# A change to a kernel

A Trainium2 kernel in raw Bass. Each change is traced through the code before it is run; then its result is given, and at the end why.

## The inputs

From the reference program:

~~~python
D_MODEL = 1024
BATCH = 1
SEQ = 256
DEPTH = 1
DEC_BATCH = 1
DEC_SEQ = 512
PAST_LEN = 128
GRID_W = 64
N_MEM = 256
ATT_HEADS = 8
ATT_KV_HEADS = 2
HEAD_DIM = 64
ATT_WIDTH = ATT_HEADS * HEAD_DIM
KV_WIDTH = ATT_KV_HEADS * HEAD_DIM
Q_BLOCK = 128
ROPE_THETA = 10000.0
ROPE_AXIS_DIM = HEAD_DIM // 2
CONV_WIDTH = D_MODEL - ATT_WIDTH
CONV_KSIZE = 31
MIX_WIDTH = ATT_WIDTH + CONV_WIDTH
IN_WIDTH = ATT_WIDTH + 2 * KV_WIDTH + 2 * CONV_WIDTH
MEM_HEADS = 4
MEM_HEAD_DIM = D_MODEL // MEM_HEADS
N_GROUPS = 4
EXPERTS_PER_GROUP = 8
N_EXPERTS = N_GROUPS * EXPERTS_PER_GROUP
TOP_K = 2
D_EXPERT = 256
LN_EPS = 1e-5
RMS_EPS = 1e-6
DEEPNORM_ALPHA = (2.0 * DEPTH) ** 0.25
DEEPNORM_BETA = (8.0 * DEPTH) ** -0.25
kernel_name = 'hybrid_bidir_encoder_gqa_conformer_hmoe'
~~~

The reference program's inputs, by name, type and shape:

~~~text
x_prompt: float32 [1, 256, 1024]
x_sample: float32 [1, 512, 1024]
mem_prompt: float32 [1, 256, 1024]
mem_sample: float32 [1, 256, 1024]
ln_in_g: float32 [1024]
ln_in_b: float32 [1024]
ln_mem_g: float32 [1024]
ln_mem_b: float32 [1024]
w_in: float32 [1, 1024, 1792]
q_norm_g: float32 [1, 64]
k_norm_g: float32 [1, 64]
conv_w: float32 [1, 31, 512]
conv_b: float32 [1, 512]
conv_ln_g: float32 [1, 512]
conv_ln_b: float32 [1, 512]
w_mix_out: float32 [1, 1024, 1024]
ln1_g: float32 [1, 1024]
ln1_b: float32 [1, 1024]
w_cq: float32 [1, 1024, 1024]
w_ck: float32 [1, 1024, 1024]
w_cv: float32 [1, 1024, 1024]
w_co: float32 [1, 1024, 1024]
ln2_g: float32 [1, 1024]
ln2_b: float32 [1, 1024]
w_router_g: float32 [1, 1024, 4]
b_router_g: float32 [1, 4]
w_router_e: float32 [1, 4, 1024, 8]
b_router_e: float32 [1, 4, 8]
w_e_gate: float32 [1, 32, 1024, 256]
w_e_up: float32 [1, 32, 1024, 256]
w_e_down: float32 [1, 32, 256, 1024]
ln3_g: float32 [1, 1024]
ln3_b: float32 [1, 1024]
~~~

## The kernel

This version passes the check below. Parts that the changes do not touch are left out, as marked.

~~~python
from contextlib import ExitStack
import concourse.bass as bass
from concourse import mybir
F32 = mybir.dt.float32
BF16 = mybir.dt.bfloat16
I32 = mybir.dt.int32
U32 = mybir.dt.uint32
ALU = mybir.AluOpType
ACT = mybir.ActivationFunctionType
AX = mybir.AxisListType
P = 128
D = 1024
KC = D // P
SEQS = ((0, 256), (256, 512))
T = sum(n for _, n in SEQS)
NT = T // P
TILES = [(s, i) for s, (t0, n) in enumerate(SEQS) for i in range(t0 // P, (t0 + n) // P)]
HEADS, KV_HEADS, HD = 8, 2, 64
PAIRS = HEADS // KV_HEADS
NQK = HEADS + KV_HEADS
CONV, TAPS = 512, 31
# ... lines 22 to 25 left out
CONV_AT = tuple(t0 + 2 * PAD * s for s, (t0, n) in enumerate(SEQS))
# ... lines 27 to 30 left out
NE = GROUPS * EPG
FE = 256
NR = GROUPS + NE
LN_EPS, RMS_EPS = 1e-5, 1e-6
ALPHA = 2.0 ** 0.25
# ... lines 36 to 43 stand in the diff
ABSENT = 4096
SLOT = KC * 512
def weight_slabs(w_in, w_mix, w_ck, w_cv, w_cq, w_co):
# ... lines 47 to 52 left out
def self_units():
    out, n = [], 0
    for s, (t0, length) in enumerate(SEQS):
        for pair in range(PAIRS):
            for i in range(length // P):
                for half in range(KV_HEADS):
                    out.append((n, s, pair + PAIRS * half, i, length))
            n += 1
    return out
def cross_units():
    out, n = [], 0
    for s, (t0, length) in enumerate(SEQS):
        for h in range(MHEADS):
            for i in range(length // P):
                out.append((n, s, h, i, N_MEM))
            n += 1
    return out
SELF, CROSS = self_units(), cross_units()
QKV_ORDER = [("q", 0), ("q", 1), ("kv", 0), ("kv", 1)] + [(what, i) for i in range(2, NT) for what in ("q", "kv")]
# ... lines 72 to 84 left out
FIN_SUM = {2: 4, 3: 0, 4: 6, 5: 2}
CO_WEIGHTS_AT = {10: 0, 12: 1, 14: 2, 16: 3}
TH = T // 2
# ... lines 88 to 100 stand in the diff
    assert pos == NE and sorted(ranks) == list(range(NE - FIXED))
    return blocks, ranks
EXPERT_BLOCKS, RANK_AT = expert_blocks()
# ... lines 104 to 110 stand in the diff
    down_at = {j: 4 * j + 7 for j in range(NSB)}
    late = [(gu_at[LAST_BLOCK[n - GU_SLOTS]], 0, n, "gu") for n in range(GU_SLOTS, NE)]
    late += [(down_at[LAST_BLOCK[n - D_SLOTS]], 1, n, "d") for n in range(D_SLOTS, NE)]
    return [(what, n) for _, _, n, what in sorted(late)]
def plan_banks():
    place, used, turn = {}, [0] * 8, {}
    def take(kind, key):
        banks = {"mm": (0, 1, 2, 3), "tr": (4, 5), "pv": (6, 7), "first": (4, 5, 6, 7)}[kind]
        b = banks[turn.get(kind, 0) % len(banks)]
        turn[kind] = turn.get(kind, 0) + 1
        place[key] = (b, used[b])
        used[b] += 1
    for i in range(NT):
        for j in range(2):
            take("first", ("hT", 0, i, j))
# ... lines 126 to 132 left out
    for what, i in QKV_ORDER:
        take("mm", (what, i))
    turn["mm"] += turn["mm"] % 2
    for key in ("qT", "kT"):
# ... lines 137 to 142 left out
    for k in range(STEPS + 3):
# ... lines 144 to 151 left out
        for i in QKT_AT.get(k, ()):
            qk(i)
        for n in CK_AT.get(k, ()):
            if n % 2 == 0:
                take("pv", ("ck", n // 2))
        if MIX_AT.get(k, 1) % 2 == 0:
            take("pv", ("mix", *divmod(MIX_AT[k] // 2, 2)))
        for what, at in (("mean", MEAN_AT), ("var", VAR_AT)):
            if k == at:
                take("mm", (what, 0))
                take("mm", (what, 1))
# ... lines 163 to 176 left out
    for u in range(len(CROSS)):
        take("mm", ("xS", u))
        take("tr", ("xT", u))
# ... lines 180 to 191 left out
    take("pv", "route")
    for key in ("rank", "count", "counts", "order", "caps"):
        take("mm", key)
# ... lines 195 to 201 stand in the diff
def encoder(nc, x, mem, w_slabs, lnp, ln_cols, rope_cos, rope_sin, q_gain, k_gain, cpar_dram, w_router, b_router,
            w_gate, w_up, w_down, y):
    place, bank_uses = plan_banks()
    slab_names = [n for n, _ in w_slabs]
# ... lines 206 to 208 left out
    with ExitStack() as ctx:
        def sb(name, shape, dt=F32):
            return ctx.enter_context(nc.sbuf_tensor(name, shape, dt))
        def sem(name):
            return ctx.enter_context(nc.semaphore(name))
        ps = ctx.enter_context(nc.psum_tensor("ps", [P, 8, 512], F32))
# ... lines 215 to 253 left out
        mx_at = [(slab_names.index(f"mix{j}") % 3) for j in range(2)]
# ... lines 255 to 259 left out
        cv_at = [(slab_names.index(f"cv{j}") % 3) for j in range(2)]
# ... lines 261 to 267 left out
        co_at = [(slab_names.index(f"co{j}") % 3) for j in range(2)]
# ... lines 269 to 276 left out
        cq_at = [(slab_names.index(f"cq{j}") % 3) for j in range(2)]
# ... lines 278 to 298 left out
        xT = [hT[:, D * (2 + n):D * (3 + n)].rearrange("p (k t) -> p k t", k=KC) for n in range(2)]
# ... lines 300 to 309 left out
        before = sb("before", [P, P])
# ... lines 311 to 326 left out
        nmax = sb("nmax", [P, 4])
        rsum = sb("rsum", [P, 4])
        rinv = sb("rinv", [P, 4])
        wr = sb("wr", [P, KC, NR])
# ... lines 331 to 337 stand in the diff
        sidx = [sb(f"sidx{n}", [P, 1], U32) for n in range(2)]
        ctl = sb("ctl", [1, 1 + 2 * LIST + NE], I32)
# ... lines 340 to 343 left out
        areas = {"early": [ring[:, 2, :], 0, SLOT], "late": [gb[:, :, :].rearrange("p a d -> p (a d)"), 0, 2 * D],
                 "fixed": [qtab[:, :, :, :].rearrange("p a b c -> p (a b c)"), 0, 512],
                 "fixed2": [ktab[:, :, :, :].rearrange("p a b c -> p (a b c)"), 0, 512]}
        def rv(*shape, of="early"):
            n, area = 1, areas[of]
            for k in shape:
                n *= k
            a = area[0][:, area[1]:area[1] + n]
            area[1] += n
            assert area[1] <= area[2]
            if len(shape) == 2:
                return a.rearrange("p (a b) -> p a b", a=shape[0])
            if len(shape) == 3:
                return a.rearrange("p (a b c) -> p a b c", a=shape[0], b=shape[1])
            return a
        lg = rv(NT, NR)
        gmx, gm2 = rv(NT), rv(NT)
        geq, G = rv(NT, GROUPS), rv(NT, GROUPS)
        esel4, esel = rv(NT, GROUPS, EPG), rv(NT, EPG)
        v1, v2, m1, m2 = rv(NT), rv(NT), rv(NT), rv(NT)
        eq, H1, e2, H2 = rv(NT, EPG), rv(NT, EPG), rv(NT, EPG), rv(NT, EPG)
        both = rv(NT * NE // 2).bitcast(BF16).rearrange("p (t e) -> p t e", t=NT)
        held = [rv(NT * 3 * NE // 2).bitcast(BF16).rearrange("p (t a e) -> p t a e", t=NT, a=3) for _ in range(2)]
        rankf = [rv(NT), rv(NT)]
        keyr, beats, at_rank, atcap = rv(NE), rv(NE), rv(NE), rv(NE)
        capB = rv(P)
        low = rv(NE)
        gsum, pgrp, ev, den = (rv(NT, of="late") for _ in range(4))
        gex = rv(NT, GROUPS, of="late")
        pick = [rv(NT, GROUPS, EPG, of="late"), rv(NT, GROUPS, EPG, of="late")]
        ranks, rkp = rv(NT, NE, of="late"), rv(NT, NE, of="late")
        capr = rv(NE, of="late")
        slotf, belowf = rv(NT, of="late"), rv(NT, of="late")
        cnt, keyc, rnk, capc, excess, blocksc, base = (rv(1, of="late") for _ in range(7))
        more = rv(BLOCKS, of="late")
        hitm = rv(BLOCKS, LIST, of="late")
        lst = rv(2 * BLOCKS * LIST, of="late")
        lstb = rv(BLOCKS * LIST, of="late")
        res = rv(1 + 2 * LIST, of="late")
        tilef = [rv(NT, 2, of="fixed"), rv(NT, 2, of="fixed")]
        desc, eiota = rv(EPG, of="fixed"), rv(NE, of="fixed")
        thr, bcol = rv(BLOCKS, of="fixed"), rv(BLOCKS, of="fixed")
# ... lines 386 to 392 stand in the diff
        first_in = sem("first_in")
        slab_in = [sem(f"slab_in{n}") for n in range(3)]
# ... lines 395 to 401 left out
        dve_step, pool_step = sem("dve_step"), sem("pool_step")
# ... lines 403 to 412 left out
        h2_stored, route_exp, route_const, route_dve = sem("h2_stored"), sem("route_exp"), sem("route_const"), sem("route_dve")
# ... lines 414 to 420 left out
        rowsT_full, rowsT_a, rowsT_d = sem("rowsT_full"), sem("rowsT_a"), sem("rowsT_d")
        gu_full, silu_done, hid_ready, down_full, yo_a, yo_d = (
            sem(n) for n in ("gu_full", "silu_done", "hid_ready", "down_full", "yo_a", "yo_d"))
        hidT_full, hidT_done = sem("hidT_full"), sem("hidT_done")
        order_ready, ranked, scratch_done = sem("order_ready"), sem("ranked"), sem("scratch_done")
        low_ready = sem("low_ready")
        hot_ready, tabs_done = sem("hot_ready"), sem("tabs_done")
        prow_in = [sem(f"prow_in{n}") for n in range(2 * NT)]
        summed = sem("summed")
        diag_ready, fin_sum = sem("diag_ready"), sem("fin_sum")
        fin_mean, fin_sq, fin_std, fin_centred, fin_out = (
# ... lines 432 to 434 left out
        def full(eng, key):
            b, n = place[key]
            eng.wait_ge(bank_full[b], n + 1)
            return ps[:, b, :]
        def was_read(eng, key):
            b, n = place[key]
# ... lines 441 to 443 left out
        def free(key):
            return bank_free[place[key][0]]
# ... lines 446 to 450 left out
        def slab_wait(eng, name):
            n = slab_names.index(name)
# ... lines 453 to 455 left out
        LN_X = list(range(NT))
# ... lines 457 to 469 left out
        def _(sp):
# ... lines 471 to 477 left out
            def load_slab(n):
# ... lines 479 to 481 left out
                dst = ring[:, n % 3, 0:KC * w.shape[1]].rearrange("p (k c) -> p k c", k=KC)
                if slab_names[n] in ("mix0", "mix1"):
                    for half in range(2):
                        sp.dma_start(dst[HD * half:HD * (half + 1), 0:PAIRS, :],
                                     w[256 * half:256 * (half + 1), :].rearrange("(k p) c -> p k c", p=HD)
                                     ).then_inc(slab_in[n % 3], 16)
                    sp.dma_start(dst[:, PAIRS:KC, :],
                                 w[512:D, :].rearrange("(k p) c -> p k c", p=P)).then_inc(slab_in[n % 3], 16)
                    return
                sp.dma_start(dst, w.rearrange("(k p) c -> p k c", p=P)).then_inc(slab_in[n % 3], 16)
# ... lines 492 to 512 left out
            sp.dma_start(wr[:, :, :], w_router).then_inc(small_in, 16)
# ... lines 514 to 530 left out
            def load_gu(b, e):
                for off, w in ((0, w_gate), (2048, w_up)):
                    sp.dma_start(wgu[b][:, off:off + 2048],
                                 w[bass.ds(e, 1)].rearrange("e (p k) f -> p (e k f)", p=P)).then_inc(wgu_in[b], 16)
            def load_d(b, e):
                sp.dma_start(wd[b], w_down[bass.ds(e, 1)].rearrange("e (p k) f -> p (e k f)", p=P)).then_inc(wd_in[b], 16)
            def expert(n):
                if n < FIXED:
                    return n
                c = 1 + 2 * LIST + RANK_AT[n - FIXED]
                return sp.value_load(ctl[0:1, c:c + 1], min_val=0, max_val=NE - 1)
# ... lines 542 to 598 left out
        def gb_wait(eng, n):
            if n in LN_1:
                eng.wait_ge(gb1_in, 32)
            else:
                eng.wait_ge(gb_in, 32 * (1 + [n in ns for ns in (LN_2, LN_3)].index(True)))
# ... lines 604 to 613 left out
        def pool_gain(pool, n):
            if n in SHORT or n in FOLD:
                return
            rows, g, _ = ln_rows(n)
            gb_wait(pool, n)
            pool.wait_ge(ln_hat, hats(n))
            nc.gpsimd.tensor_tensor(rows, rows, g, ALU.mult).then_inc(ln_gain, 1)
        def act_hat(act, n):
            if n in SHORT:
                return
            rows, _, _ = ln_rows(n)
# ... lines 625 to 627 left out
        def dve_stats(dve, n, link):
            rows, _, _ = ln_rows(n)
# ... lines 630 to 637 left out
        def dve_bias(dve, n, link):
            rows, g, b = ln_rows(n)
# ... lines 640 to 648 left out
            nc.vector.tensor_tensor(rows, rows, b, ALU.add).then_inc(ln_done, 1)
        @block.gpsimd
        def _(pool):
            steps = [0]
            def link(ins):
                steps[0] += 1
                ins.then_inc(pool_step, 1)
                pool.wait_ge(pool_step, steps[0])
# ... lines 657 to 663 left out
            g.affine_select(out=ident[:, :], in_=ident[:, :], compare_op=ALU.not_equal, fill=1.0, base=0,
                            pattern=[[-1, P]], channel_multiplier=1).then_inc(const_pool, 1)
            g.affine_select(out=before[:, :], in_=ones[:, :], compare_op=ALU.is_gt, fill=0.0, base=0,
                            pattern=[[1, P]], channel_multiplier=-1).then_inc(const_pool, 1)
            pool.wait_ge(const_pool, 6)
            g.tensor_copy(ones_h[:, :], ones[:, :]).then_inc(route_const, 1)
            g.tensor_copy(before_h[:, :], before[:, :]).then_inc(route_const, 1)
# ... lines 671 to 687 left out
            g.iota(tvals[:, :, :, 0], pattern=[[P, NT], [0, 2]], base=0, channel_multiplier=1).then_inc(const_pool, 1)
            g.iota(tvals[:, :, :, 1], pattern=[[P, NT], [T, 2]], base=0, channel_multiplier=1).then_inc(const_pool, 1)
            pool.wait_ge(const_pool, 8)
            link(g.iota(tab[:, BLOCKS * NE * 2:], pattern=[[0, 2]], base=BIG, channel_multiplier=0))
            g.iota(tinit[:, :], pattern=[[0, T * NE // P * 2]], base=BIG, channel_multiplier=0).then_inc(const_ready, 1)
# ... lines 693 to 725 left out
            for u in range(len(SELF)):
                width = SELF[u][4]
                if u % 2 == 0:
                    pool.wait_ge(inv_ready, u // 2 + 1)
                g.tensor_scalar(sprob[u % 4][:, 0:width], sprob[u % 4][:, 0:width], rinv[:, u % 4:u % 4 + 1],
                                None, ALU.mult).then_inc(prob_ready, 1)
            norms(LN_1, lag=0)
            for u in range(len(CROSS)):
                width = CROSS[u][4]
                pool.wait_ge(inv_ready, STEPS + u + 1)
                g.tensor_scalar(prob[u % 4][:, 0:width], prob[u % 4][:, 0:width], rinv[:, u % 4:u % 4 + 1],
                                None, ALU.mult).then_inc(prob_ready, 1)
            for a, st in ((desc, (-1, EPG, EPG)), (eiota, (1, NE, 0)), (thr, (C, BLOCKS, 0)),
                          (bcol, (NE, BLOCKS, -BLOCKS * NE)), (riota[1], (1, P, 0)), (riota[2], (1, P, P)),
                          (krow, (-1, NE, NE - 1))):
                g.iota(a, pattern=[[st[0], st[1]]], base=st[2], channel_multiplier=0,
# ... lines 742 to 747 stand in the diff
                   allow_small_or_imprecise_dtypes=True).then_inc(route_const, 1)
            g.iota(kcol, pattern=[[0, 1]], base=NE - 1, channel_multiplier=-1,
                   allow_small_or_imprecise_dtypes=True).then_inc(route_const, 1)
# ... lines 751 to 767 stand in the diff
                else:
                    e = expert(x)
                    g.tensor_copy(dst[:, :], tabs[:, 2 + y, bass.ds(NE * k + e, 1)]).then_inc(signal, 1)
                pool.wait_ge(signal, j + 1)
                pool.sem_inc(index_seen, 1)
            def expert(n):
                if n < FIXED:
                    return n
                c = 1 + 2 * LIST + RANK_AT[n - FIXED]
                return pool.value_load(ctl[0:1, c:c + 1], min_val=0, max_val=NE - 1)
            def rows_to(b):
                g.indirect_dma_start(xg[b], None, h2_dram, bass.IndirectOffsetOnAxis(ap=gidx[b][:, :], axis=0),
                                     bounds_check=last_token, oob_is_err=False).then_inc(rows_in[b], 16)
            def rows_from(b):
                g.indirect_dma_start(pair_dram, bass.IndirectOffsetOnAxis(ap=sidx[b][:, :], axis=0), yo[b], None,
# ... lines 783 to 788 left out
            def scatter(j):
# ... lines 790 to 792 left out
                pool.wait_ge(yo_a, j + 1)
                pool.wait_ge(yo_d, j + 1)
                rows_from(j % 2)
            def col(c):
                return tab[:, bass.ds(2 * c, 1)], tab[:, bass.ds(2 * c + 1, 1)]
            pool.wait_ge(route_dve, 5)
            for k in range(2):
                g.tensor_scalar(held[k][:, :, 0, :], pick[k].rearrange("p t g e -> p t (g e)"), ecol, None,
                                ALU.mult).then_inc(low_ready, 1)
            pool.wait_ge(h2_stored, 16 * NT)
            pool.wait_ge(tabs_done, 1)
# ... lines 804 to 806 left out
            pool.wait_ge(tabs_done, 3)
# ... lines 808 to 818 left out
            with pool.If(n_over > 0):
                pool.wait_ge(table_init, 16)
                for k in range(2):
                    pool.wait_ge(slots_ready, k + 1)
                    for i in range(NT):
                        g.indirect_dma_start(table_dram, bass.IndirectOffsetOnAxis(ap=slots[:, k, i:i + 1], axis=0),
# ... lines 825 to 830 left out
                with pool.Fori(0, LIST // 2) as i:
                    with pool.If(2 * i < n_over):
                        cs = [pool.value_load(ctl[0:1, bass.ds(1 + LIST + 2 * i + b, 1)], min_val=0,
# ... lines 834 to 851 left out
        def _(act):
            a = nc.scalar
            def transposed_out(key, dst, n=4):
                bank = full(act, key)
                a.activation(dst, bank[:, 0:n * P].rearrange("p (k t) -> p k t", k=n), ACT.Copy)
# ... lines 857 to 859 left out
            def rows_T(layer, i):
                for j in range(2):
                    key = ("hT", layer, i, j)
                    bank = full(act, key)
                    dst = (catv if layer == 2 else hTv)[:, 4 * j:4 * j + 4, i * P:(i + 1) * P]
                    a.activation(dst, bank.rearrange("p (k t) -> p k t", k=4), ACT.Copy).then_inc(free(key), 1)
# ... lines 866 to 916 left out
            def qk_T(i):
                for key, dst, n in ((("qT", i), qT[:, :, i * P:(i + 1) * P], 4), (("kT", i), kT[:, i * P:(i + 1) * P], 1)):
                    bank = full(act, key)
                    src = bank.rearrange("p (k t) -> p k t", k=4) if n == 4 else bank[:, 0:P]
                    a.activation(dst, src, ACT.Copy).then_inc(free(key), 1)
            act.wait_ge(tabs_ready, 1)
            act.wait_ge(resid_done, NT)
            for what, i in QKV_ORDER:
                r = raw[i]
                bank = full(act, (what, i))
                h0, n = (0, HEADS) if what == "q" else (HEADS, KV_HEADS)
# ... lines 928 to 962 left out
            def group_out(g):
                n, s, h, i, _ = SELF[4 * g]
# ... lines 965 to 967 left out
            def self_exps(k):
                act.wait_ge(max_ready, k + 1)
                for u in (2 * k, 2 * k + 1):
                    width = SELF[u][4]
# ... lines 972 to 977 left out
            def self_turned(k):
                n, s, h, i, width = SELF[2 * k + 1]
# ... lines 980 to 983 left out
                a.activation(PTP[k // 2 % 2][:, 1, 0:m, i % 2 * P:(i % 2 + 1) * P],
                             bank[:, 0:width].rearrange("p (k t) -> p k t", k=m), ACT.Copy).then_inc(free(key), 1)
# ... lines 986 to 1068 left out
            def block_act(j, b):
# ... lines 1070 to 1072 left out
                a.activation(act_g[b], ps[:, b, 0:FE], ACT.Silu).then_inc(silu_done, 1)
            def block_act_out(j, b, uses):
# ... lines 1075 to 1077 left out
                a.activation(yo[b][:, 0:512], ps[:, 2, :], ACT.Copy).then_inc(yo_a, 1)
# ... lines 1079 to 1095 left out
            def fin_stats(k):
                if k in FIN_SUM:
                    act.wait_ge(fin_sum, k - 1)
                    rows = ps[:, FIN_SUM[k]:FIN_SUM[k] + 2, :]
                else:
                    act.wait_ge(summed, 2 * k + 2)
                    rows = hres[:, k, :].rearrange("p (a d) -> p a d", a=2)
# ... lines 1103 to 1114 left out
        def _(dve):
            v = nc.vector
            steps = [0]
            def link(ins):
                steps[0] += 1
                ins.then_inc(dve_step, 1)
                dve.wait_ge(dve_step, steps[0])
# ... lines 1122 to 1152 left out
            def tap(c, k, at, width, n):
                src, out = upad[:, c, at + k:at + k + width], acc[:, c, at:at + width]
                if k == 0:
                    ins = v.tensor_scalar(out, src, cpar[:, c, 0:1], cpar[:, c, TAPS:TAPS + 1], ALU.mult, ALU.add)
                else:
                    dve.wait_ge(conv_done, n)
                    ins = v.scalar_tensor_tensor(out=out, in0=src, scalar=cpar[:, c, k:k + 1], in1=out,
                                                 op0=ALU.mult, op1=ALU.add)
                ins.then_inc(conv_done, 1)
# ... lines 1162 to 1169 left out
            def rotate(i):
                pos = i - SEQS[TILES[i][0]][0] // P
# ... lines 1172 to 1175 left out
                A, B = rtmp
# ... lines 1177 to 1223 left out
            def softmax(kind, units, u0):
# ... lines 1225 to 1227 left out
                def turned(u):
                    n, s, h, i, width = units[u]
# ... lines 1230 to 1234 left out
                    v.tensor_copy(PT[n % 2][:, 0:m, i * P:(i + 1) * P],
                                  bank[:, 0:width].rearrange("p (k t) -> p k t", k=m)).then_inc(free(key), 1)
# ... lines 1237 to 1251 left out
            def pair_max(k):
                width = SELF[2 * k][4]
# ... lines 1254 to 1265 left out
            def pair_turned(k):
                n, s, h, i, width = SELF[2 * k]
# ... lines 1268 to 1271 left out
                v.tensor_copy(PTP[k // 2 % 2][:, 0, 0:m, i % 2 * P:(i % 2 + 1) * P],
                              bank[:, 0:width].rearrange("p (k t) -> p k t", k=m)).then_inc(free(key), 1)
            def residual(key, i, j):
                bank = full(dve, key)
                rows = hres[:, i, 512 * j:512 * (j + 1)]
# ... lines 1277 to 1328 left out
            def mix_rows(a, n):
                (A11, A12), (A21, A22) = mx_rows(a)
                if n == 1:
                    ins = v.tensor_tensor(mxS["S1"], A21, A22, ALU.add)
                elif n == 2:
                    dve.wait_ge(mx_combined, 1 + 8 * a)
                    ins = v.tensor_tensor(mxS["S2"], mxS["S1"], A11, ALU.subtract)
                elif n == 3:
                    ins = v.tensor_tensor(mxS["S3"], A11, A21, ALU.subtract)
                else:
                    dve.wait_ge(mx_combined, 2 + 8 * a)
                    ins = v.tensor_tensor(mxS["S4"], A12, mxS["S2"], ALU.subtract)
                ins.then_inc(mx_combined, 1)
# ... lines 1342 to 1495 left out
            def term_sum(a, term):
# ... lines 1497 to 1502 left out
                elif term == "P6":
# ... lines 1504 to 1506 left out
                elif term == "P7":
# ... lines 1508 to 1511 left out
                elif term == "P4":
                    add_term(a, term, e, 0).then_inc(f, 1)
                elif term == "P5":
# ... lines 1515 to 1553 left out
            dve.wait_ge(small_in, 32)
            bank = full(dve, "route")
            v.tensor_tensor(lg, bank[:, 0:NT * NR].rearrange("p (t n) -> p t n", t=NT),
# ... lines 1557 to 1563 stand in the diff
                return a.rearrange("p (a e) -> p a e", a=1).to_broadcast([P, NT, n])
            def first_max(vals, n, top, mask, tmp, out):
                link(v.tensor_reduce(top, vals, AX.X, ALU.max))
# ... lines 1567 to 1593 left out
            bank = full(dve, "rank")
            v.tensor_copy(ranks, bank[:, 0:NT * NE].rearrange("p (t e) -> p t e", t=NT)).then_inc(free("rank"), 1)
            was_read(dve, "rank")
# ... lines 1597 to 1612 stand in the diff
                    table(1, 64, P).then_inc(tabs_done, 1)
                    return
                table(1 + m, 0, P).then_inc(tabs_done, 1)
            for k in range(2):
                link(v.tensor_tensor(rkp, ranks, pk[k], ALU.mult))
                link(v.tensor_reduce(rankf[k], rkp, AX.X, ALU.add))
            spread(0)
# ... lines 1620 to 1626 left out
            tabled(0)
# ... lines 1628 to 1634 left out
            spread(1)
            bank = full(dve, "order")
            v.tensor_copy(ctl[:, 1 + 2 * LIST:1 + 2 * LIST + NE], bank[0:1, 0:NE]).then_inc(order_ready, 1)
            bank = full(dve, "caps")
# ... lines 1639 to 1645 stand in the diff
                link(v.tensor_tensor(ranks, ranks, along(capr, NE), ALU.subtract))
                link(v.scalar_tensor_tensor(out=ranks, in0=ranks, scalar=float(NE), in1=along(eiota, NE),
# ... lines 1648 to 1658 left out
            def late_weights():
# ... lines 1660 to 1666 left out
                bank = full(dve, "base")
                link(v.tensor_copy(base[0:NE], bank[0:NE, 0:1]))
                link(v.tensor_scalar(hitm[0:NE], jb[0:NE], base[0:NE], None, ALU.is_equal))
# ... lines 1670 to 1672 left out
            def late_list():
                bank = full(dve, "list")
# ... lines 1675 to 1691 left out
            def block_dve_T(j, b):
                dve.wait_ge(rowsT_full, j + 1)
                v.tensor_copy(xT[b][:, 4:8, :], ps[:, 5, :].rearrange("p (k t) -> p k t", k=4)).then_inc(rowsT_d, 1)
            def block_dve_hT(j, b):
                dve.wait_ge(hidT_full, j + 1)
                v.tensor_copy(hidT[b], ps[:, 6, 0:2 * P].rearrange("p (k t) -> p k t", k=2)).then_inc(hidT_done, 1)
            def block_dve(j, b):
                dve.wait_ge(silu_done, j + 1)
                v.tensor_tensor(hid[b], act_g[b], ps[:, b, FE:2 * FE], ALU.mult).then_inc(hid_ready, 1)
            def block_dve_out(j, b, uses):
# ... lines 1702 to 1704 left out
                v.tensor_copy(yo[b][:, 512:1024], ps[:, 3, :]).then_inc(yo_d, 1)
            block_dve_T(0, 0)
            for m in range(NSB):
# ... lines 1708 to 1716 left out
                elif m == 1:
                    late_weights()
                elif m == 2:
# ... lines 1720 to 1737 left out
            def fin_centre(k):
                dve.wait_ge(fin_sq, k + 1)
                if k in FIN_SUM:
                    dve.wait_ge(fin_sum, k - 1)
                    rows = ps[:, FIN_SUM[k]:FIN_SUM[k] + 2, :].rearrange("p a d -> p (a d)")
                else:
                    rows = hres[:, k, :]
# ... lines 1745 to 1761 left out
        def _(pe):
            t = nc.tensor
            def claim(key):
                b, n = place[key]
                if n:
                    pe.wait_ge(bank_free[b], n)
                return ps[:, b, :]
            def done(key, last):
                last.then_inc(bank_full[place[key][0]], 1)
# ... lines 1771 to 1841 left out
            def attention(kind, units, u0):
                def scores(u):
                    n, s, h, i, width = units[u]
# ... lines 1845 to 1853 left out
                def turn(u):
                    width = units[u][4]
# ... lines 1856 to 1860 left out
                def values(n):
# ... lines 1862 to 1865 left out
                    _, s, h, _, width = units[us[0]]
# ... lines 1867 to 1893 left out
            def self_scores(k):
                for u in (2 * k, 2 * k + 1):
                    n, s, h, i, width = SELF[u]
# ... lines 1897 to 1901 left out
            def self_turn(k):
                for u in (2 * k, 2 * k + 1):
                    width = SELF[u][4]
# ... lines 1905 to 1943 left out
            def channel_mean(what):
                for s, (t0, length) in enumerate(SEQS):
                    if what == "mean":
                        pe.wait_ge(chan_sum, s + 1)
                        rows = part[:, t0:t0 + length]
                    else:
                        pe.wait_ge(sq_sum, 1)
                        rows = convsq[:, 0, t0:t0 + length]
# ... lines 1952 to 2038 left out
            def cq_term(term, w, rows):
                wk = w.rearrange("p (k c) -> p k c", k=4)
                for c in range(CQ_CHUNKS):
                    bank = claim(("cq", term, c))
                    for k in range(4):
                        last = t.matmul(bank[:, 0:TH], wk[:, k, c * P:(c + 1) * P], rows[:, k, :],
# ... lines 2045 to 2065 left out
            def route(i):
                for j in range(2):
                    was_read(pe, ("hT", 2, i, j))
                for k in range(KC):
                    last = t.matmul(logits[:, i * NR:(i + 1) * NR], catv[:, k, i * P:(i + 1) * P], wr[:, k, :],
# ... lines 2071 to 2073 left out
            logits = claim("route")
            def co_term(a, term, rows, w):
                bank, wk = claim(("co7", a, term)), w.rearrange("p (k c) -> p k c", k=4)
                for k in range(4):
                    last = t.matmul(bank, rows[:, k, :], wk[:, k, :], start=(k == 0), stop=(k == 3))
# ... lines 2079 to 2100 left out
            for i in range(2 * CO_PAIRS, NT):
                for j in range(2):
# ... lines 2103 to 2105 left out
                    if j == 0:
                        route(i - 4)
                h2_T(i - 2)
            route(2)
            h2_T(NT - 2)
            route(3)
            route(4)
            h2_T(NT - 1)
            done("route", route(NT - 1))
            pe.wait_ge(route_dve, 4)
            bank = claim("rank")
            t.matmul(bank[:, 0:NT * NE], before_h[:, :], both.rearrange("p t e -> p (t e)"), start=True, stop=False)
            for i in range(NT - 1):
                m = NT - 1 - i
                last = t.matmul(bank[:, (i + 1) * NE:NT * NE].rearrange("p (t e) -> p t e", t=m), ones_h[:, :],
# ... lines 2121 to 2128 stand in the diff
                    pe.wait_ge(hot_ready, 2 * m + k + 1)
                    for i in range(NT):
                        last = t.matmul(bank[:, 0:3 * NE], hot[m % 2][k][:, i, :],
                                        held[k][:, i, :, :].rearrange("p a e -> p (a e)"),
                                        start=(k == 0 and i == 0), stop=(k == 1 and i == NT - 1))
                done(key, last)
            bank = claim("count")
# ... lines 2136 to 2138 left out
            bank = claim("counts")
# ... lines 2140 to 2142 left out
            first(0)
            pe.wait_ge(ranked, 1)
            bank = claim("order")
# ... lines 2146 to 2148 left out
            bank = claim("caps")
            last = t.matmul(bank[:, 0:NE], capB[0:NE], ident[0:NE, 0:NE], start=True, stop=True)
# ... lines 2151 to 2156 stand in the diff
                done("base", last)
            def late_list():
# ... lines 2159 to 2161 left out
                t.matmul(ps[0:1, 7, 0:w], ecol[0:NE], hits, start=True, stop=True)
                last = t.matmul(ps[0:1, 7, w:2 * w], ones[0:NE, 0:1], hits, start=True, stop=True)
                done("list", last)
            def block_T(j, b, uses):
# ... lines 2166 to 2169 left out
                for c in range(KC):
                    last = t.transpose(ps[:, 4 + c // 4, c % 4 * P:(c % 4 + 1) * P], xg[b][:, c:D:KC],
                                       ident[:, :])
                last.then_inc(rowsT_full, 1)
            def gu_out(h0, h1, b):
                return ps[h0:h1, b, :].rearrange("p (m f) -> p m f", m=2)
            def gu_of(slot, k):
                return wgu[slot].rearrange("p (m k f) -> p m k f", m=2, k=KC)[:, :, k, :]
            def block_gu(j):
# ... lines 2179 to 2181 left out
                for n in experts_of(j):
                    pe.wait_ge(wgu_in[n % GU_SLOTS], 32 * (n // GU_SLOTS + 1))
# ... lines 2184 to 2192 stand in the diff
                                        start=(k == 0), stop=(k == KC - 1))
                last.then_inc(gu_full, 1)
            def block_hT(j, b):
# ... lines 2196 to 2198 left out
                for k in range(2):
                    last = t.transpose(ps[:, 6, k * P:(k + 1) * P], hid[b][:, k:FE:2], ident[:, :])
                last.then_inc(hidT_full, 1)
            def block_down(j):
                b = j % 2
                pe.wait_ge(hidT_done, j + 1)
                for n in experts_of(j):
                    pe.wait_ge(wd_in[n % D_SLOTS], 16 * (n // D_SLOTS + 1))
# ... lines 2207 to 2218 stand in the diff
            block_T(0, 0, 0)
            for m in range(NSB):
# ... lines 2221 to 2229 left out
                elif m == 2:
# ... lines 2231 to 2235 left out
            with pe.Fori(0, LIST // 2) as i:
                with pe.If(2 * i < n_over):
                    for b in range(2):
# ... lines 2239 to 2243 left out
                        for k in range(KC):
                            last = t.matmul(gu_out(0, P, b), xT[b][:, k, :], gu_of(b, k), start=(k == 0),
# ... lines 2246 to 2253 left out
                        for n in range(2):
                            for k in range(2):
                                last = t.matmul(ps[:, 2 + n, :], hidT[b][:, k, :], w[:, k, n * 512:(n + 1) * 512],
# ... lines 2257 to 2261 left out
            for k, b in FIN_SUM.items():
                for j in range(2):
                    t.matmul(ps[:, b + j, :], ident[:, :], hres[:, k, 512 * j:512 * (j + 1)], start=True, stop=False)
            for k, b in FIN_SUM.items():
                for c in range(2):
                    pe.wait_ge(prow_in[2 * k + c], 16)
                    for j in range(2):
                        last = t.matmul(ps[:, b + j, :], diag[k, c], prow[2 * k + c][:, 512 * j:512 * (j + 1)],
                                        start=False, stop=(c == 1))
                last.then_inc(fin_sum, 1)
def rope_tables():
    import numpy as np
    n = max(length for _, length in SEQS)
# ... lines 2275 to 2312 left out
~~~

## The check

Each version is built for the chip and then run in the instruction-level simulator with its race detector on. The run must end, and the outputs must be finite and agree with the reference within bounds. A version can fail by a data race, a semaphore race, a deadlock, NaN or inf, wrong values, a read of memory that it has not written, or a refusal by the build. The simulator fills memory that was never written with NaN and refuses most reads of bytes that still belong to an earlier tile.

## Change 1, to the kernel above

~~~diff
--- before.py
+++ after.py
@@ -36,8 +36,8 @@
 C = P
 BLOCKS = T // C
 FIXED = 6
-RANK_CAP = (256,) * 2 + (128,) * 6 + (64,) * 24
-MIX = "BPMPMPMPBPMPMPMPP"
+RANK_CAP = (256,) * 2 + (128,) * 6 + (64,) * 10 + (32,) * 8 + (64,) * 6
+MIX = "BPMPMPMPBPMQMMQ"
 GU_SLOTS, D_SLOTS = 6, 6
 LIST = 16
 BIG = 4095
@@ -88,13 +88,16 @@
 def expert_blocks():
     blocks = [("pair", n, n + 1) for n in range(0, FIXED, 2)]
     ranks, pos = [], FIXED
-    nxt = {"B": 0, "M": RANK_CAP.index(128), "P": RANK_CAP.index(64)}
+    nxt = {"B": 0, "M": RANK_CAP.index(128), "P": RANK_CAP.index(64), "Q": RANK_CAP.index(32)}
+    size = {"B": 1, "M": 1, "P": 2, "Q": 4}
     for what in MIX:
         if what == "P":
             blocks.append(("pair", pos, pos + 1))
+        elif what == "Q":
+            blocks.append(("quad", pos, pos + 3))
         else:
             blocks += [("one", pos, half) for half in range(2 if what == "B" else 1)]
-        for _ in range(2 if what == "P" else 1):
+        for _ in range(size[what]):
             ranks.append(nxt[what])
             nxt[what] += 1
             pos += 1
@@ -104,7 +107,7 @@
 NSB = len(EXPERT_BLOCKS)
 def experts_of(j):
     kind, a, b = EXPERT_BLOCKS[j]
-    return (a, b) if kind == "pair" else (a,)
+    return {"pair": (a, b), "quad": tuple(range(a, a + 4))}.get(kind, (a,))
 LAST_BLOCK = {n: max(j for j in range(NSB) if n in experts_of(j)) for n in range(NE)}
 def load_order():
     gu_at = {j: 4 * j for j in range(NSB)}
@@ -195,7 +198,7 @@
     take("tr", "firstD")
     for key in ("firstA", "firstB"):
         take("pv", key)
-    for key in ("base", "list"):
+    for key in ("firstQ", "base", "list"):
         place[key] = (7, used[7])
         used[7] += 1
     return place, used
@@ -331,7 +334,7 @@
         br = sb("br", [P, NR])[:, :]
         tvals = sb("tvals", [P, NT, 2, 2], I32)
         slots = sb("slots", [P, 2, NT], U32)
-        tabs = sb("tabs", [P, 4, 2 * NE], U32)
+        tabs = sb("tabs", [P, 5, 2 * NE], U32)
         tab = sb("tab", [P, BLOCKS * NE * 2 + 2], I32)
         tinit = tab[:, 0:T * NE // P * 2]
         gidx = [sb(f"gidx{n}", [P, 1], U32) for n in range(2)]
@@ -386,7 +389,7 @@
         krow, kcol, caprank = rv(NE, of="fixed"), rv(1, of="fixed"), rv(NE, of="fixed")
         ecol = rv(1, of="fixed")
         riotaD = rv(P, of="fixed")
-        riota = [riotaD, rv(P, of="fixed2"), rv(P, of="fixed2")]
+        riota = [riotaD] + [rv(P, of="fixed2") for _ in range(3)]
         jb = rv(BLOCKS, LIST, of="fixed2")
         bank_full = [sem(f"bank_full{b}") for b in range(8)]
         bank_free = [sem(f"bank_free{b}") for b in range(8)]
@@ -742,6 +745,8 @@
                        allow_small_or_imprecise_dtypes=True).then_inc(route_const, 1)
             g.iota(riotaD.rearrange("p (h r) -> p h r", h=2), pattern=[[0, 2], [1, P // 2]], base=0, channel_multiplier=0,
                    allow_small_or_imprecise_dtypes=True).then_inc(route_const, 1)
+            g.iota(riota[3].rearrange("p (h r) -> p h r", h=4), pattern=[[0, 4], [1, P // 4]], base=0, channel_multiplier=0,
+                   allow_small_or_imprecise_dtypes=True).then_inc(route_const, 1)
             g.iota(jb, pattern=[[-1, BLOCKS], [1, LIST]], base=0, channel_multiplier=0,
                    allow_small_or_imprecise_dtypes=True).then_inc(route_const, 1)
             g.iota(ecol, pattern=[[0, 1]], base=0, channel_multiplier=1,
@@ -751,17 +756,25 @@
             for a, row1 in ((tilef[0], 0), (tilef[1], T)):
                 g.iota(a, pattern=[[P, NT], [row1, 2]], base=-ABSENT, channel_multiplier=0,
                        allow_small_or_imprecise_dtypes=True).then_inc(route_const, 1)
-            for r0, r1 in ((0, 2), (2, 8), (8, NE)):
+            for r0, r1 in ((0, 2), (2, 8), (8, 18), (18, 26), (26, NE)):
                 g.memset(caprank[:, r0:r1], float(RANK_CAP[r0])).then_inc(route_const, 1)
             g.memset(tabs[:, 0:2, :], 0).then_inc(route_const, 1)
-            pool.wait_ge(route_const, 19)
+            pool.wait_ge(route_const, 22)
             g.tensor_scalar(krow[:, 0:FIXED], krow[:, 0:FIXED], -1.0e6, None, ALU.add).then_inc(route_const, 1)
             g.tensor_scalar(kcol[0:FIXED, :], kcol[0:FIXED, :], -1.0e6, None, ALU.add).then_inc(route_const, 1)
             norms(LN_2, lag=0)
             last_token, last_pair = pool.to_reg(T - 1), pool.to_reg(2 * T - 1)
             def row_index(j, k, dst, signal):
                 kind, x, y = EXPERT_BLOCKS[j]
-                if kind == "pair":
+                if kind == "quad":
+                    pool.wait_ge(tabs_done, 4)
+                    for q in range(4):
+                        e, rows = expert(x + q), slice(32 * q, 32 * q + 32)
+                        ins = g.tensor_copy(dst[rows, :], tabs[rows, 4, bass.ds(NE * k + e, 1)])
+                        if q < 3:
+                            link(ins)
+                    ins.then_inc(signal, 1)
+                elif kind == "pair":
                     e, f = expert(x), expert(y)
                     g.tensor_tensor(dst[:, :], tabs[:, 0, bass.ds(NE * k + e, 1)], tabs[:, 1, bass.ds(NE * k + f, 1)],
                                     ALU.add).then_inc(signal, 1)
@@ -1557,7 +1570,7 @@
                             br.rearrange("p (a n) -> p a n", a=1).to_broadcast([P, NT, NR]),
                             ALU.add).then_inc(free("route"), 1)
             was_read(dve, "route")
-            dve.wait_ge(route_const, 21)
+            dve.wait_ge(route_const, 24)
             def over(a, n):
                 return a.rearrange("p (t a) -> p t a", a=1).to_broadcast([P, NT, n])
             def along(a, n):
@@ -1597,16 +1610,18 @@
             def spread(m):
                 for k in range(2):
                     if m > 1:
-                        full(dve, "firstD")
+                        full(dve, ("firstD", "firstA")[m - 2])
                     v.tensor_tensor(hot[m % 2][k], along(riota[m], P), over(rankf[k], P), ALU.is_equal).then_inc(hot_ready, 1)
             def tabled(m):
-                first = full(dve, ("firstD", "firstA", "firstB")[m])
+                first = full(dve, ("firstD", "firstA", "firstB", "firstQ")[m])
                 def table(n, p0, p1):
                     return v.scalar_tensor_tensor(
                         out=tabs[p0:p1, n, :].rearrange("p (a e) -> p a e", a=2),
                         in0=first[p0:p1, NE:3 * NE].rearrange("p (a e) -> p a e", a=2), scalar=float(ABSENT),
                         in1=low[p0:p1].rearrange("p (a e) -> p a e", a=1).to_broadcast([p1 - p0, 2, NE]),
                         op0=ALU.add, op1=ALU.add)
+                if m:
+                    dve.wait_ge(tabs_done, m)
                 link(v.tensor_copy(low, first[:, 0:NE]))
                 if m == 0:
                     table(0, 0, 64)
@@ -1639,7 +1654,9 @@
             v.tensor_copy(capr, bank[:, 0:NE])
             tabled(1)
             spread(2)
+            spread(3)
             tabled(2)
+            tabled(3)
             v.tensor_copy(belowf, rankf[0]).then_inc(scratch_done, 1)
             def late_slots():
                 dve.wait_ge(scratch_done, 1)
@@ -2121,8 +2138,10 @@
                                 both[:, i:i + 1, :].to_broadcast([P, m, NE]), start=False, stop=(m == 1))
             done("rank", last)
             def first(m):
-                key = ("firstD", "firstA", "firstB")[m]
-                bank = claim(key)
+                key = ("firstD", "firstA", "firstB", "firstQ")[m]
+                if m == 3:
+                    pe.wait_ge(tabs_done, 2)
+                bank = ps[:, place[key][0], :] if m == 3 else claim(key)
                 if m == 0:
                     pe.wait_ge(low_ready, 2)
                 for k in range(2):
@@ -2151,6 +2170,7 @@
             done("caps", last)
             first(1)
             first(2)
+            first(3)
             def late_base():
                 pe.wait_ge(counts_in, 1)
                 last = t.matmul(ps[0:NE, 7, 0:1], before[0:NE, 0:NE], blocksc[0:NE], start=True, stop=True)
@@ -2184,9 +2204,10 @@
                 if j >= 2:
                     pe.wait_ge(hid_ready, j - 1)
                 for k in range(KC):
-                    if EXPERT_BLOCKS[j][0] == "pair":
+                    if EXPERT_BLOCKS[j][0] != "one":
+                        w = P // len(experts_of(j))
                         for h, n in enumerate(experts_of(j)):
-                            last = t.matmul(gu_out(64 * h, 64 * h + 64, b), xT[b][:, k, 64 * h:64 * h + 64],
+                            last = t.matmul(gu_out(w * h, w * h + w, b), xT[b][:, k, w * h:w * h + w],
                                             gu_of(n % GU_SLOTS, k), start=(k == 0), stop=(k == KC - 1))
                     else:
                         last = t.matmul(gu_out(0, P, b), xT[b][:, k, :], gu_of(EXPERT_BLOCKS[j][1] % GU_SLOTS, k),
@@ -2207,12 +2228,12 @@
                 if j >= 1:
                     pe.wait_ge(yo_a, j)
                     pe.wait_ge(yo_d, j)
-                pair = EXPERT_BLOCKS[j][0] == "pair"
+                width = P // len(experts_of(j))
                 for n in range(2):
                     for k in range(2):
                         for h, x in enumerate(experts_of(j)):
                             w = wd[x % D_SLOTS].rearrange("p (k f) -> p k f", k=2)
-                            h0, h1 = (64 * h, 64 * h + 64) if pair else (0, P)
+                            h0, h1 = width * h, width * (h + 1)
                             last = t.matmul(ps[h0:h1, 2 + n, :], hidT[b][:, k, h0:h1], w[:, k, n * 512:(n + 1) * 512],
                                             start=(k == 0), stop=(k == 1))
                 last.then_inc(down_full, 1)
~~~

### Trace

1. Hunks in order.
- `RANK_CAP` gains eight ranks of 32; `MIX` gains "Q".
- `expert_blocks` and `experts_of` gain "quad", four experts.
- `plan_banks` puts "firstQ" in bank 7 ahead of "base" and "list".
- `tabs` gains row 4; `riota` gains `riota[3]` in "fixed2".
- GpSimd: one more iota, five `caprank` memsets, `route_const` 19→22, and a quad branch in `row_index` (`tabs_done`, `pool_step`, `dst` by 32 partitions).
- VectorE: `route_const` 21→24, `spread(3)`, `tabled(3)`, a wait on `tabs_done`.
- TensorE: `first(3)` without `claim`; width 32 in `block_gu` and `block_down`.

2. Block plan. "BPMPMPMPBPMQMMQ" holds 2 B, 6 M, 5 P and 2 Q, so 2+6+10+8 = 26 = NE−FIXED experts. The ranks are B 0–1, M 2–7, P 8–17, Q 18–25, which is `range(26)`, so the assert holds. NSB goes from 3+4+6+9 = 22 to 3+4+6+5+2 = 20. The quads are block 16 (experts 22–25) and block 19 (28–31). The memset ranges (0,2), (2,8), (8,18), (18,26), (26,32) match `RANK_CAP`.

3. Space. "fixed2" holds 3×128 + BLOCKS×LIST = 384+96 = 480 ≤ 512. `tabs` grows by 64×4 = 256 bytes per partition; the total cannot be formed.

4. `route_const`. One iota and two memsets add 3. Before the wait: 2 copies + 7 loop iotas + `riotaD`, `riota[3]`, `jb`, `ecol`, `kcol` (5) + 2 `tilef` + 5 + 1 memsets = 22. The two `tensor_scalar` give 24. Both constants agree, so `riota[3]` is written before `spread(3)`.

5. Weight slots. Quad 16 uses slots 4, 5, 0, 1 and quad 19 uses 4, 5, 0, 1: distinct inside each block. Expert 28's gate load follows block 16's gate step (key 64) and its down load follows key 71; block 19's gate step is at 76. The slot holders of experts 22–25 are 16–19 in blocks 11, 12, 12, 13, all earlier than 16. No load waits on the block that needs it. The loop's waits are in left-out lines 542–598.

6. Bank 7. After "route" (pv), "firstA" and "firstB" take the next two pv turns. TensorE's `first(3)` waits `tabs_done` ≥ 2. `tabs_done` counts 1 after `tabled(0)`, 2 after `tabled(1)`, 3 and 4 after the next two. Does 2 cover the last read of bank 7? It does if "firstA" lies in bank 7. The pv parity rests on left-out lines. One printed sign: `late_base` writes `ps[0:NE, 7, 0:1]` with no `claim`. If "route" took 6, then A = 7 and B = 6, and `tabs_done` 2 comes from `table(2, 0, P)`, the last read of A's bank; the `low` copy before it is linked. In that case the wait closes it. If A = 6 and B = 7, `first(3)` would overwrite "firstB" unread and conflict with `tabled(2)`. The printed lines do not fix which.

7. `bank_full[7]`. "firstQ" takes use n, "base" n+1, "list" n+2; `done` runs in TensorE order `first(3)`, `late_base`, `late_list`, so `full` counts match. `late_base` overwrites bank 7 after `counts_in`; VectorE raises that in the late part, after `scratch_done`, whose lines are left out. `tabled(3)` precedes `belowf` copy's `scratch_done` on the VectorE queue. The increment sits on a later instruction; the Trainium skill's "PSUM — Partial Sum Buffer" calls the VectorE queue strict FIFO. `tabled(2)` stood in this position before, reading bank 6 or 7. The new read of bank 7 by `table(4, 0, P)` has no printed wait on `tabs_done` 4 ahead of `late_base`. The link is `counts_in`, which lies behind several further VectorE instructions and `dve.wait_ge(scratch_done, 1)`; its site is unseen. This stays a possible conflict, not a shown one.

8. `hot`. `spread(3)` rewrites `hot[1][k]`, read by `first(1)`; `full(dve, "firstA")` waits for the last of those matmuls. `hot_ready` reaches 7 and 8, the values `2*3+k+1` that `first(3)` awaits. Can `hot_ready` be met by different increments? All come from VectorE in order, one each. Deadlock test: VectorE `tabled(1)`, `spread(2)`, `spread(3)` need only A and D; `first(2)` needs 5, 6; `first(3)` needs `tabs_done` 2 and 7, 8. No cycle forms.

9. `low`. `tabled(m)` rewrites `low` after `tabs_done` ≥ m, which is the previous table's completion. For m = 1, the value 1 sits on `table(1, 64, P)` only, with `table(0, 0, 64)` ahead of it in the queue, unchanged. For m = 3, `table(1 + m, 0, P)` writes row 4 on all partitions, so every quarter the quad reads is written.

10. Table values. `riota[3]` at position p is p mod 32, so row p of the table holds the token with in-expert rank p mod 32. Quarter q of `dst` takes expert x+q's ranks 0–31, matching cap 32 in `caprank`; the excess goes through `capr` to the overflow list. One one-hot match per (p, expert) keeps the bf16 sums exact as for "firstD". Are 16 list entries enough? Each overflow block is one of an expert's excess; experts ranked 18–25 by count out of 1536 pairs average below 48, so some exceed 32. Up to 8 new entries can be added to those of other experts. The counts depend on the inputs and cannot be formed here; exceeding 16 would be a fault.

11. Quad `row_index`. `pool.wait_ge(tabs_done, 4)` orders the read of row 4. Copies start at partitions 0, 32, 64, 96, input and output alike, U32 to U32 in SBUF, with values below 2^24. The first three are linked, the last raises `signal` once, so `signal` ≥ j+1 covers all 128 indices. Four `value_load` registers per call, against two for a pair; the Trainium skill does not say how many a sequencer has. Total `expert` calls per k that make a `value_load` stay 26 plus repeats for B.

12. Quad matmuls. In `block_gu`, w = 32: outputs at partitions 0, 32, 64, 96, stationary [128, 32], moving 512 columns. The Trainium skill's "TensorE: Matmul & The Clock Gate" allows tile positions at 0/32/64/96 and reports a measured 4×4 packing; it also lists `xdata[3]` with a quadrant-3 bug marked unsupported, and its column example uses three tiles. A refusal at partition 96 is therefore a risk that the printed lines do not settle. Four groups interleave in one bank: each `start=True` clears only its own quadrant, so they are independent per the PSUM page. These are column tiles, permitted in one bank. `block_down` repeats this in banks 2 and 3; width 128 for "one" gives (0, P) as before.

13. Weighing. No fault is certain on the printed lines: counts 22/24, `hot_ready`, `tabs_done` and the plan all agree. The possible faults, in order met: a build refusal of the matmul output at partition 96 or of registers; a bank 7 conflict, from the pv parity or `late_base`; overflow of `LIST`. The riskiest new access is `first(3)` writing bank 7 unclaimed, closed by `pe.wait_ge(tabs_done, 2)` when "firstA" holds bank 7. The forecast is a pass, with moderate confidence.

Verdict before the run: it passes the check (chance of passing: 57 in 100).

### Result

The version failed with a data race.

~~~text
RaceCondition: Serialization hazard (Pool instruction with Q7 core 2 reading SBUF partitions 32-47 then Pool instruction with Q7 core 0 reading SBUF partitions 32-47): the earlier instruction completes at semaphore $190 >= 112 and engine Pool has only waited for $190 >= 96 when the current instruction issues; two Q7 cores both reading, or both writing, the same 16 SBUF partitions at the same time can corrupt data and hang the Pool engine (seen on trn2 hardware). Make the Pool engine wait for the earlier instruction's completion before it issues the current one.
Earlier instruction:
I-2150 :  PL DMACopy wait:S[yo_d]>=13 out=[dt.float32@pair_rows_set:[[1024, 1536], [1, 1024]]] in=[dt.float32@hT_set+4096:[[6144, 128], [1, 1024]], dt.uint32@sidx0_set:[[1, 128], [1, 1]], R[Pool_val_1535_1504]] queue=qPoolDynamic mode=Copy oob_is_err=False cce_op=AluOpType.bypass single_packet=False ant_dge_precooked=False  update:S[rows_out0]+=16
Current instruction:
I-2179 :  PL TensorCopy out=[dt.uint32@gidx0_set+32:[[1, 32], [1, 1]]] in=[dt.uint32@tabs_set:R[Pool_tmp_2184][[320, 32], [1, 1]]]  update:S[pool_step]++1
~~~

## Trying a fix

The message says that the scatter from `sidx0`, which waits for `yo_d` 13 (j = 12), lets core 2 read partitions 32-47. The copy into `gidx0` from partition 32 lets core 0 read the same partitions, because cores count from the operand's start. That scatter is the seventh on `rows_out0`: 7 × 16 = 112, while Pool has waited only for 96. Block 16 is the first quad; its `slice(32 * q, 32 * q + 32)` copies set this off. Pair and one indices start at partition 0. `link` orders only the copies among themselves. Every gather and scatter issued earlier must complete before the shifted copies, so both helpers need counting. Waiting inside the quad branch covers `gidx`, `sidx` and block 19 without enlarging `tabs`.

~~~diff
--- before.py
+++ after.py
@@ -765,8 +765,12 @@
             norms(LN_2, lag=0)
             last_token, last_pair = pool.to_reg(T - 1), pool.to_reg(2 * T - 1)
+            gathers, scatters = [0, 0], [0, 0]
             def row_index(j, k, dst, signal):
                 kind, x, y = EXPERT_BLOCKS[j]
                 if kind == "quad":
                     pool.wait_ge(tabs_done, 4)
+                    for b in range(2):
+                        pool.wait_ge(rows_in[b], 16 * gathers[b])
+                        pool.wait_ge(rows_out[b], 16 * scatters[b])
                     for q in range(4):
                         e, rows = expert(x + q), slice(32 * q, 32 * q + 32)
@@ -790,7 +794,9 @@
                 return pool.value_load(ctl[0:1, c:c + 1], min_val=0, max_val=NE - 1)
             def rows_to(b):
+                gathers[b] += 1
                 g.indirect_dma_start(xg[b], None, h2_dram, bass.IndirectOffsetOnAxis(ap=gidx[b][:, :], axis=0),
                                      bounds_check=last_token, oob_is_err=False).then_inc(rows_in[b], 16)
             def rows_from(b):
+                scatters[b] += 1
                 g.indirect_dma_start(pair_dram, bass.IndirectOffsetOnAxis(ap=sidx[b][:, :], axis=0), yo[b], None,
                                      bounds_check=last_pair, oob_is_err=False).then_inc(rows_out[b], 16)
~~~

At block 16 the wait on `rows_out0` becomes 112 if scatter 12 is the last one issued there, and pending gathers are covered too. Only DMAs already issued are counted, so no wait should need later Pool work. The count assumes that each helper adds 16 once; 112 supports this for scatters. No memory is added. Remaining risks are another Pool access in left-out lines, and a later bank or list fault hidden so far. Chance of passing: 77 in 100.

The patched version passed the check.

The pass bears out that waiting for `rows_in` and `rows_out` in the quad branch removes the reported race; the patched version was not run on a chip. This cures the fault: the shifted copies remain, but no counted gather or scatter is still in flight. It gives up overlap, holding even the q = 0 copy, which starts at partition 0. The message names only `rows_out0`; the waits on `rows_in` and `rows_out1` were not tested apart from it. The main-loop lines, and those that call `row_index` and `rows_to`, are left out, so which of those DMAs are in flight at each quad cannot be read off; only the scatter of j = 12 is shown by the message.

## Why change 1 failed

The rule comes from the message: two different Q7 cores must not both read, or both write, the same 16 SBUF partitions at once, whatever the tensor. Before the change, the pair and "one" branches used `dst[:, :]`, so in both branches each core kept its own partitions, and overlap with an indirect DMA did no harm. The message reports corruption and hangs on trn2 hardware.

The trace in hindsight. Step 11 went wrong: "Copies start at partitions 0, 32, 64, 96, input and output alike" was taken as enough. It did not ask which core serves partition 32 when an instruction starts there, and it checked `tabs_done`, `link` and `signal` but never the Pool neighbours. The printed code showed indirect DMAs (`rows_to`, `rows_from`) on the same queue with no wait on their completion in the quad branch. Step 13 then ranked three other risks.

Those risks stand in the patched version unchanged: matmul outputs at partition 96, four `expert` loads, unclaimed `first(3)`, and `LIST` = 16 all passed the check.

Step 5 misplaces holders: experts 16 and 17 sit in block 11, 18 in blocks 12 and 13, and 19 in block 14, all still earlier than 16. Step 7 says that VectorE raises `counts_in`, which no printed line shows. Step 10's "so some exceed 32" does not follow, since an average below 48 allows every count to be under 32; nor is that average sure, since the 26 ranked experts can average more than 48 when the six fixed ones average less. Step 8 omits that `tabled(1)` also awaits `tabs_done` 1. The counts 22/24, 480 and NSB 20 hold.

To carry over. When a change makes the operands of Pool instructions start at different partitions, list the instructions that may be in flight together, indirect DMAs included. Look for 16 partitions that two different cores both read, or both write, even where the tensors differ. For each such pair, check for a wait that covers the completion of the earlier instruction before the later one is issued.
